# A change to a kernel

A Trainium2 kernel in Tile for eight cores. Each change is traced through the code before it is run; then its result is given, and at the end why.

## The inputs

From the reference program:

~~~python
D_MODEL = 1024
BATCH = 1
SEQ = 2048
DEPTH = 1
CHUNK = 64
EPS = 1e-6
NEG = -1e30
A_HEADS = 8
A_KV_HEADS = 2
A_HEAD_DIM = 64
A_WINDOW = 128
A_WIN_CHUNKS = A_WINDOW // CHUNK
B_HEADS = 8
B_HEAD_DIM = 64
B_KV_RANK = 128
IDX_HEADS = 8
IDX_DIM = 64
TOPK_MAX = 256
Q_BLOCK = 128
REL_BUCKETS = 32
REL_MAX_DIST = 128
N_BIAS_HEADS = A_HEADS + B_HEADS
D_FF = ((-(-8 * D_MODEL // 3)) + 255) // 256 * 256
A_Q_W = A_HEADS * A_HEAD_DIM
A_KV_W = A_KV_HEADS * A_HEAD_DIM
B_Q_W = B_HEADS * B_HEAD_DIM
IDX_Q_W = IDX_HEADS * IDX_DIM
SPLITS = [A_Q_W, A_KV_W, A_KV_W, B_Q_W, B_KV_RANK, IDX_Q_W, IDX_DIM, IDX_HEADS, D_MODEL, D_MODEL]
D_IN = sum(SPLITS)
kernel_name = "hybrid_swa_sink_dsa_gated_trunk"
_drawn_inputs = setup_float32
def setup_float32(seed: int = 0) -> dict:
    key = jax.random.key(0)
    ks = jax.random.split(key, 20)
    f32 = jnp.float32
    def nrm(k, shape, scale):
        return jax.random.normal(k, shape, f32) * scale
    def gain(k, shape):
        return 1.0 + 0.02 * jax.random.normal(k, shape, f32)
    return {
        "x": jax.random.normal(ks[0], (BATCH, SEQ, D_MODEL), f32),
        "norm1_g": gain(ks[1], (DEPTH, D_MODEL)),
        "w_in": nrm(ks[2], (DEPTH, D_MODEL, D_IN), D_MODEL ** -0.5),
        "rel_bias": nrm(ks[3], (REL_BUCKETS, N_BIAS_HEADS), 0.5),
        "sinks": nrm(ks[4], (DEPTH, A_HEADS), 0.5),
        "kv_norm_g": gain(ks[5], (DEPTH, B_KV_RANK)),
        "w_uk": nrm(ks[6], (DEPTH, B_KV_RANK, B_HEAD_DIM), B_KV_RANK ** -0.5),
        "w_uv": nrm(ks[7], (DEPTH, B_KV_RANK, B_HEAD_DIM), B_KV_RANK ** -0.5),
        "w_branch_a": nrm(ks[8], (DEPTH, A_Q_W, D_MODEL), A_Q_W ** -0.5),
        "w_branch_b": nrm(ks[9], (DEPTH, B_Q_W, D_MODEL), B_Q_W ** -0.5),
        "w_out": nrm(ks[10], (DEPTH, D_MODEL, D_MODEL), D_MODEL ** -0.5),
        "norm2_g": gain(ks[11], (DEPTH, D_MODEL)),
        "w_ffn_gate": nrm(ks[12], (DEPTH, D_MODEL, D_FF), D_MODEL ** -0.5),
        "w_ffn_up": nrm(ks[13], (DEPTH, D_MODEL, D_FF), D_MODEL ** -0.5),
        "w_ffn_down": nrm(ks[14], (DEPTH, D_FF, D_MODEL), D_FF ** -0.5),
        "norm_f_g": gain(ks[15], (D_MODEL,)),
    }
def setup_float32(seed=0):
    import zlib
    import numpy as np
    out = dict(_drawn_inputs(seed))
    spreads = {}
    factors = {'norm1_g': 5.125, 'sinks': 8.0, 'kv_norm_g': 8.0, 'norm2_g': 3.851, 'norm_f_g': 2.862}
    for name, (base, spread) in spreads.items():
        noise = np.random.default_rng([zlib.crc32(name.encode()), seed]).standard_normal(out[name].shape)
        drawn = base * np.exp(spread * noise) if base else spread * noise
        out[name] = __import__('jax').numpy.asarray(drawn.astype(out[name].dtype))
    for name, factor in factors.items():
        out[name] = (out[name] * factor).astype(out[name].dtype)
    return out
def setup_inputs():
    return {k: jnp.asarray(v).astype(jnp.bfloat16) for k, v in setup_float32(0).items()}
~~~

## The kernel

This version passes the check below. Parts that the changes do not touch are left out, as marked.

~~~python
import concourse.bass as bass
from concourse import mybir
from concourse.masks import make_identity
from concourse.replica_groups import get_cc_xor_peer_info
F32 = mybir.dt.float32
BF = mybir.dt.bfloat16
FR = mybir.dt.float32r
AF = mybir.ActivationFunctionType
OP = mybir.AluOpType
AX = mybir.AxisListType.X
P = 128
D = 1024
KT = 8
DFF = 2816
NF = 22
EPS = 1e-6
NEG = -1e30
GROUPS = [list(range(8))]
SEGS = [(15, 0, 165), (14, 165, 192), (13, 192, 210), (12, 210, 224), (11, 224, 233), (10, 233, 240),
        (9, 240, 244), (8, 244, 248), (7, 248, 249), (6, 249, 250), (5, 250, 251), (4, 251, 252),
        (3, 252, 253), (2, 253, 254), (1, 254, 255), (0, 255, 256), (17, 256, 257), (18, 257, 258),
        (19, 258, 259), (20, 259, 260), (21, 260, 261), (22, 261, 262), (23, 262, 263), (24, 263, 267),
        (25, 267, 271), (26, 271, 278), (27, 278, 287), (28, 287, 301), (29, 301, 319), (30, 319, 346),
        (31, 346, 383)]
ROWW = 384
LAST = (0, 1, 6, 7, 2, 3, 4, 5)
BYDMA = 6
KF = 6
KA = 5
HAIR = 2.0 ** -20
DVE_COUNT = 11 * P
def input_shard_spec():
    return {}
def bcast_rows(ap1d, n=P):
    return ap1d.unsqueeze(0).partition_broadcast(n) if False else ap1d.unsqueeze(0).to_broadcast([n, ap1d.shape[0]])
class K:
    def __init__(self, tc, ins, outs):
        self.tc, self.nc, self.ins, self.outs = tc, tc.nc, ins, outs
        self.wdma = self.nc.sync
        self.pb, self.rb = 3, 2
    def rstd_of(self, sb, junk, src, n, name, behind=None):
        nc = self.nc
        ms = sb.tile([P, 1], F32, tag="sm_" + name + "a", bufs=2, name="ms")
        sq = nc.scalar.activation(junk, src, AF.Square, scale=float(n) ** -0.5, accum_out=ms[:])
        if behind:
            self.after(sq, behind)
        rs = sb.tile([P, 1], F32, tag="sm_" + name + "b", bufs=2, name="rs")
        nc.gpsimd.tensor_scalar(ms[:], ms[:], EPS, None, OP.add)
        self.rsop = nc.gpsimd.tensor_tensor(rs[:], ms[:], self.mhalf[:, 0:1], OP.pow).ins.name
        return rs
    def norm_h(self, sb, x, rs, hbf, hlo, c0):
        nc = self.nc
        h = sb.tile([P, D], F32, tag="r", bufs=self.rb, name="h")
        nc.vector.scalar_tensor_tensor(h[:], x, rs[:], self.g1b[:], OP.mult, OP.mult)
        self.to_cols(h[:], hbf, hlo, c0)
    def to_cols(self, h, hbf, hlo, c0):
        nc = self.nc
        for half in range(2):
            ps = self.ps.tile([P, 512], F32, tag="tp", bufs=2, name="pst")
# ... lines 60 to 62 left out
            v = ps[:].rearrange("p (k c) -> p k c", k=4)
            dst = hbf[:, half * 4:half * 4 + 4, c0:c0 + P]
            self.nop = nc.scalar.copy(dst, v).ins.name
            if hlo is None:
                continue
            nc.vector.tensor_tensor(hlo[:, half * 4:half * 4 + 4, c0:c0 + P], v, dst, OP.subtract)
    def krhs(self, kt, prow, b0, nb, hl=None):
        s0 = 15 - b0
        e = s0 - nb
        bs = slice(b0, b0 + nb) if b0 < 8 else slice(s0, e if e >= 0 else None, -1)
        cs = slice(0, P) if b0 < 8 else slice(P, 2 * P)
        return kt[prow, bs, cs] if hl is None else kt[prow, bs, hl, cs]
    def kblk(self, kt, prow, b):
        return kt[prow, b, 0:P] if b < 8 else kt[prow, 15 - b, P:2 * P]
    def vblk(self, b):
        return self.vg[:, b, 0:64] if b < 8 else self.vg[:, 15 - b, 64:128]
    def prologue(self):
        nc, tc, ins, per, ps = self.nc, self.tc, self.ins, self.per, self.ps
# ... lines 81 to 84 left out
        self.g1b = pro.tile([P, D], BF, name="g1b")
        nc.scalar.dma_start(out=self.g1b[:], in_=bcast_rows(ins["norm1_g"][0]))
        pid = nc.partition_id()
        self.pid = pid
        tab = pro.tile([16, 32], BF, name="tab")
        wI = pro.tile([P, KT, 720], BF, name="wI")
        kvg = pro.tile([P, 1], BF, name="kvg")
        wuk = pro.tile([P, 64], BF, name="wuk")
        wuv = pro.tile([P, 64], BF, name="wuv")
        xh = pro.tile([P, D], BF, name="xh")
        sk = pro.tile([P, 8], BF, name="sk")
        self.W = [per.tile([P, 4096], BF, name=f"W{i}") for i in range(4)]
        self.R = [per.tile([P, 4096], BF, name=f"R{i}") for i in range(3)]
        self.wi = 0
        self.xt = [per.tile([P, D], BF, name=f"x{t}") for t in range(2)]
        with tc.manual_schedule(engines={mybir.EngineType.SP}):
            for t in range(2):
                off = pid * P if t == 0 else (15 - pid) * P
                nc.sync.dma_start(out=self.xt[t][:], in_=ins["x"][0, bass.ds(off, P), :])
            nc.sync.dma_start(out=wI[:, 0:4, 8:720], in_=win[:, 0:4, 1280:1992])
            nc.sync.dma_start(out=wI[:, 4:8, 8:720], in_=win[:, 4:8, 1280:1992])
            nc.sync.dma_start(out=xh[0:64], in_=ins["x"][0, bass.ds(((pid * 2 + 31) & 31) * 64, 64), :])
            nc.sync.dma_start(out=xh[64:128], in_=ins["x"][0, bass.ds((15 - pid) * P - 64, 64), :])
            nc.sync.dma_start(out=kvg[:], in_=ins["kv_norm_g"][0].unsqueeze(1))
            nc.sync.dma_start(out=wuk[:], in_=ins["w_uk"][0])
            nc.sync.dma_start(out=wuv[:], in_=ins["w_uv"][0])
            with nc.allow_non_contiguous_dma("tiny table"):
                nc.sync.dma_start(out=tab[:], in_=ins["rel_bias"].rearrange("b h -> h b"))
            nc.sync.dma_start(out=sk[:], in_=bcast_rows(ins["sinks"][0]))
            self.wbq, self.waq, self.wkv = self.wcols(768, 512), self.wcols(0, 512), self.wcols(512, 256)
        self.g2b = per.tile([P, D], BF, name="g2b")
        self.gfb = per.tile([P, D], BF, name="gfb")
        self.kiT = per.tile([P, 8, 2, 256], BF, name="kiT")
        self.kbT = per.tile([P, 8, 256], FR, name="kbT")
        self.vg = per.tile([P, 8, P], BF, name="vg")
        pk1 = pro.tile([P, 2, 256], BF, name="pk1")
        pk2 = pro.tile([P, 256], FR, name="pk2")
        pv = pro.tile([P, P], BF, name="pv")
        self.mhalf = per.tile([P, 2], F32, name="mhalf")
        nc.vector.memset(self.mhalf[:], -0.5)
        warm = pro.tile([P, 1], F32, name="warm")
        with tc.high_priority():
            nc.scalar.activation(warm[:], self.mhalf[:, 0:1], AF.Square)
        self.idf = per.tile([P, P], F32, name="idf")
        self.idb = per.tile([P, P], BF, name="idb")
        self.accA = per.tile([P, 1024], F32, name="accA")
        self.accB = per.tile([P, 2048], F32, name="accB")
        hbf = per.tile([P, KT, 2 * P], BF, name="hbf")
        hlo = per.tile([P, KT, 2 * P], BF, name="hlo")
        self.hbf, self.hlo = hbf, hlo
        HL = (hbf, hlo)
        wukr = pro.tile([P, 2, 64], FR, name="wukr")
        wuvr = pro.tile([P, 64], FR, name="wuvr")
        kvgf = pro.tile([P, 1], F32, name="kvgf")
        latT = pro.tile([P, 256], FR, name="latT")
        self.hh = per.tile([P, KT, P], BF, name="hh")
        self.wq = per.tile([P, 16], F32, name="wq")
        self.it8 = per.tile([P, 8], F32, name="it8")
        self.sink = per.tile([P, 8], F32, name="sink")
        self.nsink = per.tile([P, 8], F32, name="nsink")
        self.lm = [per.tile([P, 2048], F32, name=f"lm{i}")[:] for i in range(2)]
        POOL = {mybir.EngineType.Pool}
        with tc.manual_schedule(engines=POOL):
            make_identity(nc, self.idf[:])
            nc.gpsimd.iota(self.accB[:], pattern=[[1, 2048]], base=0, channel_multiplier=0,
                           allow_small_or_imprecise_dtypes=True)
            nc.vector.tensor_copy(self.idb[:], self.idf[:])
            wu = ps.tile([P, 512], F32, tag="o", bufs=1, name="wu")
# ... lines 153 to 155 left out
            for i, x in enumerate(self.xt):
                junk = pro.tile([P, D], BF, tag="p", bufs=2, name="junk")
# ... lines 158 to 161 left out
            junk = pro.tile([P, D], BF, tag="p", bufs=2, name="junk")
            rss.append(self.rstd_of(pro, junk[:], xh[:], D, "n12", tdone))
            nc.gpsimd.tensor_copy(wI[:, :, 0:8], wI[:, :, 712:720])
            nc.gpsimd.tensor_scalar(self.accB[:], self.accB[:], -1e-33, 0.0, OP.mult, OP.add)
            nc.gpsimd.tensor_copy(self.accA[:], self.accB[:, :1024])
            nc.gpsimd.tensor_copy(kvgf[:], kvg[:])
            for c in range(2):
                nc.gpsimd.tensor_copy(wukr[:, c], wuk[:])
            nc.gpsimd.tensor_copy(wuvr[:], wuv[:])
            p1 = ps.tile([P, 512], F32, tag="ix", bufs=self.ixb, name="p1")
            i = 0
# ... lines 173 to 180 left out
            p2 = ps.tile([P, 2, 256], F32, tag="tp", bufs=2, name="p2")
# ... lines 182 to 188 left out
            with tc.collective(replica_groups=GROUPS, shared_outs=[self.kiT[:], self.kbT[:], self.vg[:]], sems=3) as cc:
                rv0, rv1, rv2 = cc.sems
                inc0 = cc.remote_dma_broadcast_einops(self.kiT[:], pk1[:], remote_sem=rv0, repeat="R p h f -> S p R h f")
                latn = pro.tile([P, 2, P], F32, name="latn")
                ms = pro.tile([P, 2], F32, name="msl")
                rs = pro.tile([P, 2], F32, name="rsl")
                for t in range(2):
                    junk = pro.tile([P, P], BF, tag="junk2", bufs=2, name="junk2")
                    nc.scalar.activation(junk[:], p2[:, t, 8:136], AF.Square, scale=128.0 ** -0.5, accum_out=ms[:, t:t + 1])
                nc.gpsimd.tensor_scalar(ms[:], ms[:], EPS, None, OP.add)
                nc.gpsimd.tensor_tensor(rs[:], ms[:], self.mhalf[:], OP.pow)
                for t in range(2):
                    nc.vector.tensor_scalar(latn[:, t], p2[:, t, 8:136], rs[:, t:t + 1], None, OP.mult)
                p3 = ps.tile([P, 512], F32, tag="tp", bufs=2, name="p3")
                for t in range(2):
# ... lines 204 to 206 left out
                p4 = ps.tile([P, 512], F32, tag="tp", bufs=2, name="p4")
                nc.tensor.matmul(p4[:, :256], wukr[:].rearrange("p a b -> p (a b)"), latT[:], start=True, stop=True)
                nc.scalar.copy(pk2[:], p4[:, :256])
                p5 = ps.tile([P, 512], F32, tag="tp", bufs=2, name="p5")
                for t in range(2):
                    nc.tensor.matmul(p5[:, t * 64:(t + 1) * 64], latT[:, t * P:(t + 1) * P], wuvr[:], start=True, stop=True)
                nc.vector.tensor_copy(pv[:], p5[:, :P])
                inc1 = cc.remote_dma_broadcast_einops(self.kbT[:], pk2[:], remote_sem=rv1, repeat="R p f -> S p R f")
                inc2 = cc.remote_dma_broadcast_einops(self.vg[:], pv[:], remote_sem=rv2, repeat="R p f -> S p R f")
                self.sent = cc.last_trigger.ins.name
                cc.wait_inc(rv0, inc0, acquire=[self.kiT[:]])
                cc.wait_inc(rv1, inc1, acquire=[self.kbT[:]])
                cc.wait_inc(rv2, inc2, acquire=[self.vg[:]])
            self.iqT = [per.tile([P, 2, 2, 256], BF, name=f"iqT{c2}") for c2 in range(2)]
            self.ri, self.pi, self.later = 0, 0, []
# ... lines 222 to 224 left out
            self.tg = per.tile([P, 16, 256], BF, name="tg")
            self.hx = self.tg[:].rearrange("p a b -> p (a b)").bitcast(F32)[:, 0:D]
            self.after(nc.vector.scalar_tensor_tensor(self.hx, xh[:], rss[2][:], self.g1b[:], OP.mult, OP.mult), kdone)
            self.M0 = per.tile([P, 1], F32, name="M0")
            nc.gpsimd.tensor_copy(self.sink[:], sk[:])
            nc.gpsimd.tensor_scalar(self.nsink[:], self.sink[:], -1.0, 0.0, OP.mult, OP.add)
            it8i = pro.tile([P, 8], mybir.dt.int32, name="it8i")
            nc.gpsimd.iota(it8i[:], pattern=[[1, 8]], base=0, channel_multiplier=0)
            nc.gpsimd.tensor_copy(self.it8[:], it8i[:])
            rowd = nc.dram_tensor("rowd", [2, 8, ROWW], BF)
            row = pro.tile([16, ROWW], F32, name="row")
            nc.gpsimd.memset(row[:, 383:384], 0.0)
            for b, s, e in SEGS:
                nc.gpsimd.tensor_copy(row[:, 383 - e:383 - s], tab[:, b:b + 1].to_broadcast([16, e - s]))
            rowa = pro.tile([16, ROWW], BF, name="rowa")
            nc.gpsimd.tensor_copy(rowa[:], row[:])
            c15 = pro.tile([16, 1], F32, name="c15")
            nc.gpsimd.tensor_copy(c15[:], tab[:, 15:16])
            rowb = pro.tile([16, ROWW], BF, name="rowb")
            nc.gpsimd.tensor_tensor(rowb[:], row[:], c15[:].to_broadcast([16, ROWW]), OP.subtract)
            nc.sync.dma_start(out=rowd[0], in_=rowa[0:8])
            nc.sync.dma_start(out=rowd[1], in_=rowb[8:16])
            self.row_ap = rowd[0, 0, 0:1]
        pro_cm.__exit__(None, None, None)
    def bias_tables(self, sb):
        nc = self.nc
        rvs = []
        for off, w in ((0, 192), (8 * ROWW, 256)):
            rv_ = sb.tile([P, 8, w], BF, name=f"rv{w}")
            nc.sync.dma_start(out=rv_[:], in_=bass.AP(self.row_ap.tensor, self.row_ap.offset + off,
                                                      [[1, P], [ROWW, 8], [1, w]]))
            rvs.append(rv_)
        nc.gpsimd.memset(rvs[0][0:64, :, 0:64], NEG)
        nc.gpsimd.memset(rvs[0][64:128, :, 128:192], NEG)
        self.biasA = rvs[0][:, :, ::-1]
        self.nbB = rvs[1][:, :, ::-1]
    def after(self, op, name):
        self.tc.add_manual_dep(op.ins, name,
                               mybir.DependencyInfo(mybir.DependencyClass.Sync, mybir.DependencyReason.DATA),
                               reason="order by hand")
    def after_send(self, load):
        self.after(load, self.sent)
    def iq_proj(self, w, c2):
        nc = self.nc
        for c in range(2):
            pq = self.ps.tile([P, 512], F32, tag="ix", bufs=self.ixb, name="pq")
            i = 0
            for H in (self.hbf, self.hlo):
                for k in range(KT):
                    nc.tensor.matmul(pq[:, :256], w[:, k, c * P:(c + 1) * P], H[:, k, :], start=i == 0, stop=i == 15)
                    i += 1
            nc.scalar.copy(self.iqT[c2][:, c, 0], pq[:, :256])
            nc.vector.tensor_tensor(self.iqT[c2][:, c, 1], pq[:, :256], self.iqT[c2][:, c, 0], OP.subtract)
    def wtile(self, parts):
        w = self.W[self.wi % len(self.W)]
        self.wi += 1
        for (view, src) in parts:
            self.wdma.dma_start(out=view(w), in_=src)
        return w
    def wcols(self, c0, n):
        w = self.wtile([(lambda w: w[:, :8 * n].rearrange("p (k c) -> p k c", k=8), self.win[:, :, c0:c0 + n])])
        return w[:, :8 * n].rearrange("p (k c) -> p k c", k=8)
    def wrows(self, src, k0, nk):
        v = src.rearrange("(k p) c -> p k c", p=P)
        w = self.wtile([(lambda w: w[:, :nk * 1024].rearrange("p (k c) -> p k c", k=nk), v[:, k0:k0 + nk, :])])
        return w[:, :nk * 1024].rearrange("p (k c) -> p k c", k=nk)
    def idx(self, t, b0, b1, hps=range(4), later=None):
        nc = self.nc
        acc = self.accA if t == 0 else self.accB
        for hp in hps:
            self.ri += 1
            r = self.lm[self.ri % 2].rearrange("p (e c) -> p e c", e=2)
            for g0 in range(b0, b1, 4):
# ... lines 298 to 301 left out
                px = [self.ps.tile([P, 512], F32, tag=tag, bufs=bufs, name="ix") for _ in range(2)]
                for i, (qh, kh) in enumerate(((0, 0), (0, 1), (1, 0))):
                    for e in range(2):
                        pr = slice(64 * e, 64 * e + 64)
                        nc.tensor.matmul(px[e][:, :w], self.iqT[hp // 2][pr, hp % 2, qh, t * P:(t + 1) * P],
                                         self.krhs(self.kiT, pr, g0, nb, kh), start=i == 0, stop=i == 2)
# ... lines 308 to 310 left out
            def add(hp=hp, r=r, cuts=((b0, bm), (bm, b1)) if b1 - b0 > 1 else ((b0, b1),)):
                for e in range(2):
                    h = hp * 2 + e
                    for c0, c1 in cuts:
                        a = acc[:, c0 * P:c1 * P]
                        nc.vector.scalar_tensor_tensor(a, r[:, e, (c0 - b0) * P:(c1 - b0) * P],
                                                       self.wq[:, t * 8 + h:t * 8 + h + 1], a, OP.mult, OP.add)
            if later is None:
                add()
            else:
                later.append(add)
    def topk(self, sb, tiles):
# ... lines 323 to 326 left out
        for t, bl, acc in tiles:
            n = (bl + 1) * P
            mb = (self.iqT[0][:].rearrange("p a b c -> p (a b c)")[:, :n] if t == 0 else
                  sb.tile([P, n], BF, tag=f"mb{t}", bufs=1, name="mb")[:])
# ... lines 331 to 337 left out
            else:
                jk, u = kb[:, 0:n], sb.tile([P, 2048], BF, tag="p", bufs=self.pb, name="u")[:, :n]
            S.append((t, n, acc, mb, jk, u))
        def s1(t, nm):
            return sb.tile([P, 1], F32, tag=f"k{t}{nm}", bufs=2, name=nm)
# ... lines 343 to 352 left out
        def bisect(lo0, width, iters, act):
# ... lines 354 to 384 left out
            return cand
        lo = bisect(-1.0, 2.0, 9, [t for t, *_ in S if t == 0 and len(S) > 1])
        for t, n, acc, mb, jk, u in S:
            rM2, nf = s1(t, "rM2"), s1(t, "nf")
# ... lines 389 to 401 left out
        for t, n, acc, mb, jk, u in S:
            z = self.lm[t][:, :n]
            v.scalar_tensor_tensor(z, jk, NEG, acc, OP.mult, OP.add)
            z8s[t] = sb.tile([P, 8], F32, tag="z8", bufs=2, name="z8")
            v.max(z8s[t][:], z)
        for t, n, acc, mb, jk, u in S:
# ... lines 408 to 410 left out
            oh = sb.tile([P, 8], F32, tag="oh", bufs=2, name="oh")
            v.tensor_scalar(oh[:], self.it8[:], rk[:], None, OP.is_equal)
            oz = sb.tile([P, 8], F32, tag="oz", bufs=2, name="oz")
# ... lines 414 to 418 left out
    def hold(self, op):
        if self.held:
            self.after(op, self.held)
            self.held = None
    def attn(self, sb, t, bl, mb, *fill):
# ... lines 424 to 431 left out
        else:
            ring = [self.lm[0], self.lm[1], self.kiT[:].rearrange("p a b c -> p (a b c)").bitcast(F32),
                    self.accB[:]]
        (nc.gpsimd if t else nc.vector).tensor_tensor(mn[:, :, :nw], self.nbB[:, :, 256 - nw:],
                                mb[:, n - nw:].unsqueeze(1).to_broadcast([P, 8, nw]), OP.add)
        den = sb.tile([P, 8], F32, tag="den", bufs=2, name="den")
        po = self.ps.tile([P, 512], F32, tag="o", bufs=1, name="po")
# ... lines 439 to 442 left out
        def qk(hp, ga, gb):
            pss = [self.ps.tile([P, 512], F32, tag="ix", bufs=self.ixb, name="lx") for _ in range(2)]
            cuts = sorted({ga, gb} | ({8} if ga < 8 < gb else set()))
            for a, b in zip(cuts[:-1], cuts[1:]):
                for e in range(2):
                    pr = slice(64 * e, 64 * e + 64)
                    nc.tensor.matmul(pss[e][:, (a - ga) * P:(b - ga) * P], self.bqT[pr, hp, t * P:(t + 1) * P],
                                     self.krhs(self.kbT, pr, a, b - a), start=True, stop=True)
            for e in range(2):
                h = hp * 2 + e
                in1 = mn[:, h, :nw] if ga == near0 else mb[:, ga * P:gb * P]
                nm = sb.tile([P, 1], F32, tag=f"nm{e}", bufs=3, name="nm")
# ... lines 455 to 458 left out
                if gb == bl + 1:
                    ps_[h] = p = sb.tile([P, 2048], BF, tag="p", bufs=self.pb, name="p")
                    exps[h] = nc.scalar.activation(p[:, :n], lms[h][:, :n], AF.Exp, bias=nm[:], scale=-1.0,
                                                   accum_out=den[:, h:h + 1]).ins.name
                    pTs[h] = pT = sb.tile([P, 16, P], BF, tag="pT4", bufs=3, name="pT")
                    if h < BYDMA:
                        nc.sync.dma_start_transpose(out=pT[:, :bl + 1, :], in_=p[:, :n])
        def trans(h, g0):
            nb = min(8, bl + 1 - g0)
            tp = self.ps.tile([P, 8, P], BF, tag="tp", bufs=2, name="tp")
            for j in range(nb):
                nc.tensor.transpose(tp[:, j], ps_[h][:, (g0 + j) * P:(g0 + j + 1) * P], self.idb[:])
            if h % 2:
                nc.vector.tensor_copy(pTs[h][:, g0:g0 + nb], tp[:, :nb])
            else:
                nc.scalar.copy(pTs[h][:, g0:g0 + nb], tp[:, :nb])
        def beside(h):
            self.held = exps[h]
            for _ in range(fill[1]):
                next(fill[0], None)
            self.held = None
        def pv(h, g0):
            for b in range(g0, min(g0 + 8, bl + 1)):
                nc.tensor.matmul(po[:, h * 64:h * 64 + 64], pTs[h][:, b], self.vblk(b), start=b == 0, stop=b == bl)
        for hp in range(5):
# ... lines 484 to 491 left out
            seq = sorted([((i + 0.5) / len(front), 0, f) for i, f in enumerate(front)] +
                         [((i + 0.6) / len(back), 1, f) for i, f in enumerate(back)], key=lambda e: e[:2])
            for _, _, (fn, *args) in seq:
                fn(*args)
        for _ in fill[0]:
            pass
        rd = sb.tile([P, 8], F32, tag="rd", bufs=2, name="rd")
        nc.vector.reciprocal(rd[:], den[:])
        self.finish_o(sb, po, rd, self.obT[:, :, t * P:(t + 1) * P])
    def finish_o(self, sb, po, rd, dst, behind=None):
        nc = self.nc
        o = sb.tile([P, 8, 64], BF, tag="onat", bufs=2, name="onat")
        op = nc.vector.tensor_tensor(o[:], po[:].rearrange("p (h d) -> p h d", h=8),
                                     rd[:].unsqueeze(2).to_broadcast([P, 8, 64]), OP.mult)
        if behind:
            self.after(op, behind)
        tp = self.ps.tile([P, 8, P], BF, tag="tp", bufs=2, name="tpo")
        of = o[:].rearrange("p h d -> p (h d)")
        for j in range(4):
            nc.tensor.transpose(tp[:, j], of[:, j * P:(j + 1) * P], self.idb[:])
        nc.scalar.copy(dst, tp[:, :4])
    def proj(self, sb, r):
        nc, ps = self.nc, self.ps
        HL = (self.hbf, self.hlo)
        hh = self.hh
        waq, wkv, wbq = self.waq, self.wkv, self.wbq
        self.bqT = sb.tile([P, 4, 256], FR, tag="bqT", bufs=1, name="bqT")
        aqT = sb.tile([P, 4, 256], FR, tag="t4", bufs=1, name="aqT")
        for w, dst, XS in ((wbq, self.bqT, HL), (waq, aqT, HL[:1])):
            for c2 in range(2):
                pq = ps.tile([P, 512], F32, tag="mm", bufs=self.mmb, name="pq2")
                for c_ in range(2):
                    c = c2 * 2 + c_
                    i = 0
                    for H in XS:
                        for k in range(KT):
                            nc.tensor.matmul(pq[:, c_ * 256:c_ * 256 + 256], w[:, k, c * P:(c + 1) * P], H[:, k, :],
                                             start=i == 0, stop=i == 8 * len(XS) - 1)
                            i += 1
                nc.scalar.activation(dst[:, c2 * 2:c2 * 2 + 2, :], pq[:].rearrange("p (a b) -> p a b", a=2), AF.Copy, scale=0.125)
        self.aqT = aqT
        self.akd = []
        for g in range(2):
            pk = ps.tile([P, 512], F32, tag="mm", bufs=self.mmb, name="pk")
# ... lines 536 to 540 left out
            ak = sb.tile([P, 2, 192], FR, tag=f"akd{g}", bufs=1, name="akd")
# ... lines 542 to 544 left out
        pv = ps.tile([P, 512], F32, tag="mm", bufs=self.mmb, name="pv2")
# ... lines 546 to 549 left out
        self.av = sb.tile([P, 3, P], BF, tag="av", bufs=1, name="av")
        nc.scalar.copy(self.av[:], pv[:, :384].rearrange("p (a b) -> p a b", a=3))
    def gates(self, sb, cs):
        nc, ps = self.nc, self.ps
        for c in cs:
            w = self.wcols(1992 + c * 512, 512)
            for b2 in range(2):
                pg = ps.tile([P, 512], F32, tag="mm", bufs=self.mmb, name="pg")
                for b_ in range(2):
                    b = b2 * 2 + b_
                    for k in range(KT):
                        self.hold(nc.tensor.matmul(pg[:, b_ * 256:b_ * 256 + 256], w[:, k, b * P:(b + 1) * P],
                                                   self.hbf[:, k, :], start=k == 0, stop=k == 7))
                        if k == 3 or k == 7 and b_ == 0:
                            yield
                j = c * 4 + b2 * 2
                with self.tc.high_priority():
                    nc.scalar.activation(self.tg[:, j:j + 2, :], pg[:].rearrange("p (a b) -> p a b", a=2), AF.Tanh, scale=0.5)
                yield
    def mixa(self, sb, t, r):
        nc = self.nc
        first = r == 0 and t == 0
        j0 = 64 if first else 0
        w = 192 - j0
        den = sb.tile([P, 8], F32, tag="dena", bufs=2, name="dena")
        nm = sb.tile([P, 8], F32, tag="nma", bufs=2, name="nma")
        pall = sb.tile([P, 2048], BF, tag="p", bufs=self.pb, name="pa")[:, :1536].rearrange("p (h c) -> p h c", h=8)
        for g in range(2):
            px = [self.ps.tile([P, 512], F32, tag="ix", bufs=self.ixb, name="px") for _ in range(2)]
            for i in range(2):
                for e in range(2):
                    h = g * 4 + i * 2 + e
                    pr = slice(64 * e, 64 * e + 64)
                    nc.tensor.matmul(px[e][:, i * 192:i * 192 + w], self.aqT[pr, h // 2, t * P:(t + 1) * P],
                                     self.akd[g][pr, t, j0:], start=True, stop=True)
            lm = sb.tile([P, 2, 384], F32, tag="r", bufs=self.rb, name="lma")
# ... lines 586 to 594 left out
        es = sb.tile([P, 8], F32, tag="es", bufs=2, name="es")
# ... lines 596 to 598 left out
        rd = sb.tile([P, 8], F32, tag="rda", bufs=2, name="rda")
        nc.vector.reciprocal(rd[:], den[:])
        behind = yield
        po = self.ps.tile([P, 512], F32, tag="o", bufs=1, name="poa")
        tp = self.ps.tile([P, 8, P], BF, tag="tp", bufs=2, name="tpa")
        for h in range(8):
            nc.tensor.transpose(tp[:, h], pall[:, h, 64:192], self.idb[:])
        pT = sb.tile([P, 16, P], BF, tag="pT4", bufs=3, name="pTa")[:, :8]
        nc.scalar.copy(pT[:], tp[:])
        hr = slice(64 * t, 64 * t + 64)
        if not first:
            tph = self.ps.tile([P, 8, P], BF, tag="tp", bufs=2, name="tph")
            for h in range(8):
                nc.tensor.transpose(tph[hr, h], pall[:, h, 0:64], self.idb[:])
            pTh = sb.tile([P, 16, P], BF, tag="pT4", bufs=3, name="pTh")[:, :8]
# ... lines 614 to 622 left out
    def resident(self):
        ins = self.ins
        wb = ins["w_branch_b"][0].rearrange("(k p) c -> p k c", p=P)
        wo = ins["w_out"][0].rearrange("(k p) c -> p k c", p=P)
        self.pre = [r[:].rearrange("p (k c) -> p k c", k=4) for r in self.R]
        for r, src in zip(self.pre, (wb, wo[:, 0:4], wo[:, 4:8])):
            self.nc.sync.dma_start(out=r, in_=src)
    def branch_a(self):
        nc = self.nc
        w = self.wrows(self.ins["w_branch_a"][0], 0, 4)
        for b2 in range(4):
            pm = self.ps.tile([P, 512], F32, tag="mm", bufs=self.mmb, name="pma")
# ... lines 635 to 642 left out
    def wffn(self, c):
        cs = slice(c * 256, c * 256 + 256)
        wg = self.ins["w_ffn_gate"][0].rearrange("(k p) c -> p k c", p=P)
        wu = self.ins["w_ffn_up"][0].rearrange("(k p) c -> p k c", p=P)
        w = self.wtile([
            (lambda w: w[:].rearrange("p (k c) -> p k c", k=8)[:, :, 0:256], wg[:, :, cs]),
            (lambda w: w[:].rearrange("p (k c) -> p k c", k=8)[:, :, 256:512], wu[:, :, cs])])
        return w[:].rearrange("p (k c) -> p k c", k=8)
    def mix(self, sb, t, x1):
        nc, ps = self.nc, self.ps
        wb, *wo = self.pre
        ts_ = slice(t * P, (t + 1) * P)
        mT = sb.tile([P, 8, P], BF, name="mT")
        for half in range(2):
            pm = ps.tile([P, 512], F32, tag="mm", bufs=self.mmb, name="pm")
            for j in range(4):
                b = half * 4 + j
                for k in range(4):
                    self.hold(nc.tensor.matmul(pm[:, j * P:(j + 1) * P], wb[:, k, b * P:(b + 1) * P],
                                               self.obT[:, k, ts_], start=k == 0, stop=k == 3))
            bs = slice(half * 4, half * 4 + 4)
            m = sb.tile([P, 4, P], F32, tag="r", bufs=self.rb, name="m")
            nc.vector.scalar_tensor_tensor(m[:], self.tg[:, 8 + half * 4:12 + half * 4, ts_], 1.0,
# ... lines 666 to 668 left out
        for c in range(2):
            pm = ps.tile([P, 512], F32, tag="mm", bufs=self.mmb, name="pm1")
            for k in range(8):
                self.hold(nc.tensor.matmul(pm[:], mT[:, k], wo[k // 4][:, k % 4, c * 512:(c + 1) * 512],
                                           start=k == 0, stop=k == 7))
            nc.vector.scalar_tensor_tensor(x1[:, c * 512:(c + 1) * 512], pm[:], 0.5,
                                           self.xt[t][:, c * 512:(c + 1) * 512], OP.mult, OP.add)
            yield
        h2 = self.iqT[1][:].rearrange("p a b c -> p (a b c)")
        rs = self.rstd_of(sb, h2, x1, D, "n2")
        nc.vector.scalar_tensor_tensor(h2, x1, rs[:], self.g2b[:], OP.mult, OP.mult)
        tp = ps.tile([P, 8, P], BF, tag="mm", bufs=self.mmb, name="tp2")
        for k in range(8):
            nc.tensor.transpose(tp[:, k], h2[:, k * P:(k + 1) * P], self.idb[:])
        nc.scalar.copy(self.h2T[:, :, ts_], tp[:])
        yield
    def ffn_unit(self, sb, c, t, tag="mm"):
        nc = self.nc
        wv = self.wchunk(c)
        ts_ = slice(t * P, (t + 1) * P)
        pf = self.ps.tile([P, 4, P], F32, tag=tag, bufs=self.mmb if tag == "mm" else 2, name="pfu")
        for q in range(4):
            for k in range(8):
                self.hold(nc.tensor.matmul(pf[:, q], wv[:, k, q * P:(q + 1) * P], self.h2T[:, k, ts_],
                                           start=k == 0, stop=k == 7))
            if q == 1:
                tt = sb.tile([P, 2, P], F32, tag="fu", bufs=2, name="fu")
                nc.scalar.activation(tt[:], pf[:, 0:2], AF.Tanh, scale=0.5)
                yield
        nc.vector.scalar_tensor_tensor(tt[:], tt[:], 1.0, pf[:, 0:2], OP.add, OP.mult)
        nc.vector.tensor_tensor(self.ffx(t, c), tt[:], pf[:, 2:4], OP.mult)
        yield
    def wchunk(self, c):
        if c not in self.fw:
            self.fw[c] = self.wffn(c)
        return self.fw[c]
    def ffx(self, t, c):
        if t == 0 and c < KF:
            return self.hbf[:].rearrange("p k c -> p (k c)").rearrange("p (f c) -> p f c", c=P)[:, c * 2:c * 2 + 2]
        return self.ffT[:, c * 2:c * 2 + 2, t * P:(t + 1) * P]
    def tail(self, sb):
        nc, ps, ins = self.nc, self.ps, self.ins
        h2T = self.h2T
        x1 = [self.accA[:], self.accB[:, 0:D]]
        self.held = None
        self.wdma = nc.sync
        for _ in self.mix(sb, 1, x1[1]):
            pass
        for c in range(KA, KF):
            for _ in self.ffn_unit(sb, c, 0, "tp"):
                pass
        for y in self.yg + [self.yr]:
            self.after(nc.gpsimd.memset(y[:], 0.0), self.rsop)
        self.ffT = ffT = sb.tile([P, NF, 256], BF, name="ffT")
        for c in range(KF, NF // 2):
            wv = self.wchunk(c)
            tag, bufs = ("mm", self.mmb) if (c - KF) % 2 else ("ix", self.ixb)
            pf = [ps.tile([P, 512], F32, tag=tag, bufs=bufs, name="pf") for _ in range(2)]
            for q in ((0, P), (P, 2 * P)) if c < KF + 2 else ((0, 2 * P),):
                for gu in range(2):
                    for j in range(2):
                        for k in range(8):
                            nc.tensor.matmul(pf[gu][:, j * 256 + q[0]:j * 256 + q[1]],
                                             wv[:, k, gu * 256 + j * P:gu * 256 + (j + 1) * P],
                                             h2T[:, k, q[0]:q[1]], start=k == 0, stop=k == 7)
            tt = sb.tile([P, 512], F32, tag="ft", bufs=2, name="ft")
            nc.scalar.activation(tt[:], pf[0][:], AF.Tanh, scale=0.5)
            nc.vector.scalar_tensor_tensor(tt[:], tt[:], 1.0, pf[0][:], OP.add, OP.mult)
            nc.vector.tensor_tensor(ffT[:, c * 2:c * 2 + 2, :], tt[:].rearrange("p (a b) -> p a b", a=2),
                                    pf[1][:].rearrange("p (a b) -> p a b", a=2), OP.mult)
        for c in range(KF):
            self.fw.pop(c, None)
            for _ in self.ffn_unit(sb, c, 1):
                pass
        wd = [self.wrows(ins["w_ffn_down"][0], c * 4, 4 if c < 5 else 2) for c in range(6)]
        with self.tc.collective(replica_groups=GROUPS, shared_outs=[y[:] for y in self.yg] + [self.yr[:]], sems=9) as cc:
            self.down(sb, wd, x1[0])
            self.send(cc, [(self.yg[0], slice(0, D), self.yo[0][:], 8)])
            self.nc.sync.dma_start(out=self.outs[0][0, 0:D, :].rearrange("(b p) c -> p b c", p=P), in_=self.yg[0][:])
            self.down_last(sb, cc, wd, x1[1])
    def down_cols(self, t, wd, x1, ms, cs, tag="ix"):
        nc = self.nc
        pd = self.ps.tile([P, 512], F32, tag=tag, bufs=self.ixb, name="pd")[:, :cs.stop - cs.start]
        for f in range(NF):
            nc.tensor.matmul(pd, self.ffx(t, f // 2)[:, f % 2], wd[f // 4][:, f % 4, cs], start=f == 0, stop=f == NF - 1)
        nc.vector.scalar_tensor_tensor(x1[:, cs], pd, 0.5, x1[:, cs], OP.mult, OP.add)
        junk = self.iqT[1][:].rearrange("p a b c -> p (a b c)")
        nc.scalar.activation(junk[:, cs], x1[:, cs], AF.Square, scale=D ** -0.5, accum_out=ms)
    def down(self, sb, wd, x1):
        nc = self.nc
        ms = sb.tile([P, 2], F32, name="ms2")
        for c in range(2):
            cs = slice(c * 512, c * 512 + 512)
            self.down_cols(0, wd, x1, ms[:, c:c + 1], cs)
            nc.vector.tensor_tensor(x1[:, cs], x1[:, cs], self.gfb[:, cs], OP.mult)
        mt = sb.tile([P, 1], F32, name="mt2")
        nc.vector.scalar_tensor_tensor(mt[:], ms[:, 0:1], EPS, ms[:, 1:2], OP.add, OP.add)
        rs = sb.tile([P, 1], F32, name="rs2")
        nc.gpsimd.tensor_tensor(rs[:], mt[:], self.mhalf[:, 0:1], OP.pow)
        nc.scalar.activation(self.yo[0][:, 0:384], x1[:, 0:384], AF.Copy, scale=rs[:])
        nc.vector.tensor_scalar(self.yo[0][:, 384:], x1[:, 384:], rs[:], None, OP.mult)
    def down_last(self, sb, cc, wd, x1):
        nc = self.nc
        ms = sb.tile([P, 3], F32, name="ms3")
        mt = sb.tile([P, 2], F32, name="mt3")
        rs = sb.tile([P, 1], F32, name="rs3")
        for i, (c0, c1) in enumerate(((0, 512), (512, 768), (768, D))):
            cs = slice(c0, c1)
            self.down_cols(1, wd, x1, ms[:, i:i + 1], cs)
            nc.vector.tensor_tensor(self.yo[1][:, cs], x1[:, cs], self.gfb[:, cs], OP.mult)
            if i == 1:
                nc.vector.scalar_tensor_tensor(mt[:, 0:1], ms[:, 0:1], EPS, ms[:, 1:2], OP.add, OP.add)
            if i < 2:
                self.send(cc, [(self.yg[1], cs, self.yo[1][:, cs], None)])
        nc.vector.tensor_tensor(mt[:, 1:2], mt[:, 0:1], ms[:, 2:3], OP.add)
        self.send(cc, [(self.yg[1], cs, self.yo[1][:, cs], None), (self.yr, slice(0, 1), rs[:], None)], 4,
                  lambda: nc.gpsimd.tensor_tensor(rs[:], mt[:, 1:2], self.mhalf[:, 0:1], OP.pow))
        with self.tc.If(self.pid == 0):
            for i in LAST:
                y, f = self.yg[1][:, i, :], self.yr[:, i, :]
                nc.vector.tensor_scalar(y[:, 0:704], y[:, 0:704], f, None, OP.mult)
                nc.scalar.activation(y[:, 704:], y[:, 704:], AF.Copy, scale=f)
                nc.sync.dma_start(out=self.outs[0][0, (15 - i) * P:(16 - i) * P, :], in_=y)
    def send(self, cc, parts, wait=0, factor=None):
        for arm in self.tc.SwitchCoreId([mybir.EngineType.Pool], n=128):
            rank = arm.logical % 8
            to = get_cc_xor_peer_info(arm.logical, rank)
            for dst, cs, src, sem in parts:
                if factor and dst is self.yr:
                    factor()
                cc.remote_dma(dst[:, rank, cs], src, remote_sem=cc.sems[rank if sem is None else sem], pid=to.peer_pid,
                              routing_id=to.peer_routing_id, dma_engine_mask=to.peer_dma_mask)
            if rank == 0:
                incs = [get_cc_xor_peer_info(arm.logical + i, i).peer_dma_mask.bit_count() for i in range(8)]
                if parts[0][3] is not None:
                    cc.wait_inc(cc.sems[8], sum(incs), acquire=[self.yg[0][:]])
                for i in LAST if wait else ():
                    cc.wait_inc(cc.sems[i], incs[i] * wait, acquire=[self.yg[1][:, i, :], self.yr[:, i, :]])
    def run(self):
        nc, tc = self.nc, self.tc
        self.ixb, self.mmb = 3, 2
        with tc.sbuf_pool(name="per", bufs=1) as per, tc.psum_pool(name="ps", bufs=1) as ps:
            self.per, self.ps = per, ps
            self.prologue()
            self.oaT = per.tile([P, 4, 256], BF, name="oaT")
            self.obT = per.tile([P, 4, 256], BF, name="obT")
            self.h2T = per.tile([P, 8, 256], BF, name="h2T")
            self.yo = [per.tile([P, D], BF, name=f"yo{t}") for t in range(2)]
            with tc.sbuf_pool(name="mid", bufs=1) as mid:
                self.bias_tables(mid)
                self.after_send(nc.sync.dma_start(out=self.g2b[:], in_=bcast_rows(self.ins["norm2_g"][0])))
                self.after_send(nc.sync.dma_start(out=self.gfb[:], in_=bcast_rows(self.ins["norm_f_g"][:])))
                for r in tc.Switch(self.pid, 8):
                    self.arm(r)
            with tc.sbuf_pool(name="tail", bufs=1) as sb:
                self.yg = [sb.tile([P, 8, D], BF, name=f"yg{t}") for t in range(2)]
                self.yr = sb.tile([P, 8, 1], F32, name="yr")
                self.W = self.W + [l.bitcast(BF) for l in self.lm] + self.R
                self.wi = 4
                self.tail(sb)
    def arm(self, r):
        tc = self.tc
        bA, bB = r, 15 - r
        self.wi = 3
        with tc.sbuf_pool(name=f"arm{r}", bufs=1) as sb:
            self.ri, self.pi = 4, 8
            for add in self.later:
                add()
            self.nc.vector.tensor_reduce(self.M0[:], self.accB[:, 0:1024], AX, OP.max, apply_absolute_value=True)
            if bA >= 2:
                self.idx(0, 0, bA + 1)
            if bB >= 8:
                self.idx(1, 8, bB + 1)
            self.to_cols(self.hx, self.hh, None, 0)
            self.proj(sb, r)
            mb = self.topk(sb, [(0, bA, self.accA[:, :(bA + 1) * P]), (1, bB, self.accB[:, :(bB + 1) * P])])
            parts = [self.mixa(sb, t, r) for t in range(2)]
            for p in parts:
                next(p)
            parts[0].send(self.lastred)
            parts[1].send(self.maskop[0 if bA >= 2 else 1])
            self.held = None
            for _ in self.gates(sb, (0, 1, 2, 3)):
                pass
            self.resident()
            self.fw = {}
            self.wdma = self.nc.gpsimd
            def beside_b():
                yield from self.mix(sb, 0, self.accA[:])
                for c in range(KA):
                    yield from self.ffn_unit(sb, c, 0)
            self.attn(sb, 0, bA, mb[0], self.branch_a(), 1)
            self.attn(sb, 1, bB, mb[1], beside_b(), 2)
            for c in range(KA, KA + 4):
                self.wchunk(c)
def kernel(tc, ins, outs):
    K(tc, ins, outs).run()
~~~

## The check

Each version is built for the chip and then run in the instruction-level simulator with its race detector on. The run must end, and the outputs must be finite and agree with the reference within bounds. A version can fail by a data race, a semaphore race, a deadlock, NaN or inf, wrong values, a read of memory that it has not written, or a refusal by the build. The simulator fills memory that was never written with NaN and refuses most reads of bytes that still belong to an earlier tile. Tile gives a tile its slot at its first write; tiles of one tag take their slots in the order in which the code first writes them, while other ready work may be reordered; a deadlock over slots is found when the kernel is built.

## Change 1, to the kernel above

~~~diff
--- before.py
+++ after.py
@@ -717,7 +717,7 @@
         for c in range(KA, KF):
             for _ in self.ffn_unit(sb, c, 0, "tp"):
                 pass
-        for y in self.yg + [self.yr]:
+        for y in self.yg:
             self.after(nc.gpsimd.memset(y[:], 0.0), self.rsop)
         self.ffT = ffT = sb.tile([P, NF, 256], BF, name="ffT")
         for c in range(KF, NF // 2):
@@ -741,7 +741,7 @@
             for _ in self.ffn_unit(sb, c, 1):
                 pass
         wd = [self.wrows(ins["w_ffn_down"][0], c * 4, 4 if c < 5 else 2) for c in range(6)]
-        with self.tc.collective(replica_groups=GROUPS, shared_outs=[y[:] for y in self.yg] + [self.yr[:]], sems=9) as cc:
+        with self.tc.collective(replica_groups=GROUPS, shared_outs=[y[:] for y in self.yg], sems=9) as cc:
             self.down(sb, wd, x1[0])
             self.send(cc, [(self.yg[0], slice(0, D), self.yo[0][:], 8)])
             self.nc.sync.dma_start(out=self.outs[0][0, 0:D, :].rearrange("(b p) c -> p b c", p=P), in_=self.yg[0][:])
@@ -771,7 +771,7 @@
         nc = self.nc
         ms = sb.tile([P, 3], F32, name="ms3")
         mt = sb.tile([P, 2], F32, name="mt3")
-        rs = sb.tile([P, 1], F32, name="rs3")
+        rs = self.yo[1][:, D:D + 2].bitcast(F32)
         for i, (c0, c1) in enumerate(((0, 512), (512, 768), (768, D))):
             cs = slice(c0, c1)
             self.down_cols(1, wd, x1, ms[:, i:i + 1], cs)
@@ -781,21 +781,20 @@
             if i < 2:
                 self.send(cc, [(self.yg[1], cs, self.yo[1][:, cs], None)])
         nc.vector.tensor_tensor(mt[:, 1:2], mt[:, 0:1], ms[:, 2:3], OP.add)
-        self.send(cc, [(self.yg[1], cs, self.yo[1][:, cs], None), (self.yr, slice(0, 1), rs[:], None)], 4,
-                  lambda: nc.gpsimd.tensor_tensor(rs[:], mt[:, 1:2], self.mhalf[:, 0:1], OP.pow))
+        nc.gpsimd.tensor_tensor(rs, mt[:, 1:2], self.mhalf[:, 0:1], OP.pow)
+        cs = slice(cs.start, D + 2)
+        self.send(cc, [(self.yg[1], cs, self.yo[1][:, cs], None)], 3)
         with self.tc.If(self.pid == 0):
             for i in LAST:
-                y, f = self.yg[1][:, i, :], self.yr[:, i, :]
+                y, f = self.yg[1][:, i, :D], self.yg[1][:, i, D:D + 2].bitcast(F32)
                 nc.vector.tensor_scalar(y[:, 0:704], y[:, 0:704], f, None, OP.mult)
                 nc.scalar.activation(y[:, 704:], y[:, 704:], AF.Copy, scale=f)
                 nc.sync.dma_start(out=self.outs[0][0, (15 - i) * P:(16 - i) * P, :], in_=y)
-    def send(self, cc, parts, wait=0, factor=None):
+    def send(self, cc, parts, wait=0):
         for arm in self.tc.SwitchCoreId([mybir.EngineType.Pool], n=128):
             rank = arm.logical % 8
             to = get_cc_xor_peer_info(arm.logical, rank)
             for dst, cs, src, sem in parts:
-                if factor and dst is self.yr:
-                    factor()
                 cc.remote_dma(dst[:, rank, cs], src, remote_sem=cc.sems[rank if sem is None else sem], pid=to.peer_pid,
                               routing_id=to.peer_routing_id, dma_engine_mask=to.peer_dma_mask)
             if rank == 0:
@@ -803,7 +802,7 @@
                 if parts[0][3] is not None:
                     cc.wait_inc(cc.sems[8], sum(incs), acquire=[self.yg[0][:]])
                 for i in LAST if wait else ():
-                    cc.wait_inc(cc.sems[i], incs[i] * wait, acquire=[self.yg[1][:, i, :], self.yr[:, i, :]])
+                    cc.wait_inc(cc.sems[i], incs[i] * wait, acquire=[self.yg[1][:, i, :]])
     def run(self):
         nc, tc = self.nc, self.tc
         self.ixb, self.mmb = 3, 2
@@ -813,7 +812,7 @@
             self.oaT = per.tile([P, 4, 256], BF, name="oaT")
             self.obT = per.tile([P, 4, 256], BF, name="obT")
             self.h2T = per.tile([P, 8, 256], BF, name="h2T")
-            self.yo = [per.tile([P, D], BF, name=f"yo{t}") for t in range(2)]
+            self.yo = [per.tile([P, D + 16 * t], BF, name=f"yo{t}") for t in range(2)]
             with tc.sbuf_pool(name="mid", bufs=1) as mid:
                 self.bias_tables(mid)
                 self.after_send(nc.sync.dma_start(out=self.g2b[:], in_=bcast_rows(self.ins["norm2_g"][0])))
@@ -821,8 +820,7 @@
                 for r in tc.Switch(self.pid, 8):
                     self.arm(r)
             with tc.sbuf_pool(name="tail", bufs=1) as sb:
-                self.yg = [sb.tile([P, 8, D], BF, name=f"yg{t}") for t in range(2)]
-                self.yr = sb.tile([P, 8, 1], F32, name="yr")
+                self.yg = [sb.tile([P, 8, D + 16 * t], BF, name=f"yg{t}") for t in range(2)]
                 self.W = self.W + [l.bitcast(BF) for l in self.lm] + self.R
                 self.wi = 4
                 self.tail(sb)
~~~

### Trace

1. The diff, hunk by hunk.
   - `tail`, memset loop: `yr` leaves the zeroing and only `self.yg` is filled.
   - `tail`, collective: `self.yr[:]` leaves `shared_outs`; `sems=9` stays.
   - `down_last`: `rs` becomes `self.yo[1][:, D:D + 2].bitcast(F32)`.
   - `down_last`, last send: the `pow` moves ahead of `send`, `cs` becomes 768 to 1026, `yr` leaves the parts, and `wait` goes from 4 to 3.
   - Final `If`: `y` is `yg[1][:, i, :D]`, and `f` is columns 1024 to 1026 seen as F32.
   - `send`: `factor` goes, and the acquire covers `yg[1]` only.
   - `run`: `yo[1]` is 1040 columns wide, `yg[1]` is `[P, 8, 1040]`, and `yr` is gone.

2. Shapes and alignment. `yo[1]` has 1040 bf16 columns, which is 2080 bytes per partition. Columns 1024 and 1025 are bytes 2048 to 2051, one F32 word, so `rs` is `[P, 1]`. Slot i of `yg[1]` starts at byte 2080·i, and its factor at 2080·i + 2048: 2048 for i = 0, 8368 for i = 3, 16608 for i = 7. All are multiples of 4, and the last word ends at 16612 of 16640. The Trainium skill's SBUF page asks that an operand start at a multiple of its element size, and each F32 view does. The row of 2080 bytes is whole in F32 words (520), so the partition step converts exactly too.

3. Is every byte sent by the last DMA written first? It reads columns 768 to 1025 of `yo[1]`. In the third loop trip, `nc.vector.tensor_tensor(self.yo[1][:, cs], ...)` writes 768 to 1023. `nc.gpsimd.tensor_tensor(rs, mt[:, 1:2], self.mhalf[:, 0:1], OP.pow)` writes 1024 and 1025. Columns 1026 to 1039 are neither written nor sent. The first two sends cover 0 to 511 and 512 to 767. No unwritten byte is read.

4. Slice bookkeeping. After the loop `cs` is `slice(768, 1024)`; `cs = slice(cs.start, D + 2)` makes it `slice(768, 1026)`. Both `dst[:, rank, cs]` and `self.yo[1][:, cs]` use it, so source and destination are `[P, 258]` in bf16. With equal dtypes there is no cast, and the F32 word travels as two 16-bit halves into the same two columns that the receiver views as F32. The word is reassembled unchanged.

5. Could a half-word be taken for NaN on the way? The low half of an F32 can carry bits that read as a bf16 NaN, about once in 256 values. The copy moves bytes and computes nothing, and no compute instruction reads these columns as bf16: `y` stops at `:D`. Both consumers take the F32 view, whose value is a finite reciprocal root of a positive mean. Only a check on raw DMA elements would object, and no printed line shows one. This remains a residual risk.

6. The operands of the `pow`. `mt[:, 1:2]` is written by `nc.vector.tensor_tensor(mt[:, 1:2], mt[:, 0:1], ms[:, 2:3], OP.add)`. `mt[:, 0:1]` comes from trip i = 1, with EPS added, and `ms[:, 2:3]` from the third `down_cols`. All are SBUF, so GpSimd may touch them. The output is F32 and no accumulator is involved.

7. Is the send ordered after the `pow`? Both the compute and the DMA issue sit on Pool, and issue order alone would not cover it. The write and the read are on the same tile `yo[1]` with overlapping columns 1024 and 1025, through a view of that tile, so the tracked read-after-write dependency carries a semaphore. The DVE write of 768 to 1023 is tracked in the same way. Earlier sends still reading 0 to 767 touch disjoint bytes.

8. Has anything been lost by moving the `pow` out of the switch arm? It ran once per executed arm and now runs once before the arms. It needs only DVE and ScalarE results of this core, and none of those wait on the last send. No waiting cycle forms; the column DMA merely leaves later.

9. Semaphore counts. Rank i's DMAs from `down_last` carry sem `None`, so they raise `cc.sems[i]` on the receiving core. There are three sends, each with one part: 0 to 512, 512 to 768 and 768 to 1026. Their total is 3·`incs[i]`, and the wait is `incs[i] * wait` with `wait` 3. The old total had a fourth DMA for `yr`, matching 4. The three DMAs share a semaphore, and the Trainium skill's DMA page warns that an intermediate count may mix completions. Here the wait is for the whole sum, which only all three can reach. `sems[8]` still belongs to `yg[0]` alone.

10. The receiver. For each i in `LAST`, `acquire=[self.yg[1][:, i, :]]` covers all 1040 columns, including the factor word that the third DMA brings. The `tensor_scalar` then writes columns 0 to 703 and the `activation` writes 704 to 1023, both in place; neither writes 1024 or 1025, so `f` is not overwritten between its two readers. The two writes are disjoint. The store reads `y` after both through the tracked tile, and `y` is `[P, 1024]`, matching 128 output rows.

11. The memset and the other users. `memset(y[:], 0.0)` covers the widened tile and is a write under the same name before the collective opens. With `yr` gone, a search of the printed code leaves no use of it: the parts, the acquire, the memset, `shared_outs`, the test in `send`, the allocation and the `If` have all changed. The first-half send still uses `self.yo[0][:]` with 1024 columns into `yg[0]`, and `16 * t` is 0 there.

12. Space. `per` grows by 32 bytes and `tail` by 256 bytes, less `yr` and `rs3`. The growth is small, and the arm pools' total cannot be formed because lines of `attn` and `topk` are left out.

13. Weighing. Counts, widths, offsets and producers all agree. The riskiest new access is the F32 read of `yg[1][:, i, D:D+2]`, closed by the `incs[i] * 3` wait with the whole-slot acquire. What remains is a raw-element check on the moved halves, or some limit on the view. The forecast is a pass.

Verdict before the run: it passes the check (chance of passing: 79 in 100).

### Result

The version produced NaN or inf.

~~~text
concourse.bass_interp.WorkerFailure: Worker process crashed during simulation: 1 (exit code 1)
Worker 1 raised bass_rust.NonfiniteError: yo1_573 has 1 nan elements, 0.0030281007751937986%
~~~

## Trying a fix

Step 5 names this fault as its risk: on worker 1 one `yo1_573` element of 33024, the third send's 128 × 258, is NaN as bf16. The repair gives `cc.remote_dma` F32 views of the same bytes; `send` serves all parts, and each word's upper half is finite.

~~~diff
--- before.py
+++ after.py
@@ -796,5 +796,6 @@
             to = get_cc_xor_peer_info(arm.logical, rank)
             for dst, cs, src, sem in parts:
-                cc.remote_dma(dst[:, rank, cs], src, remote_sem=cc.sems[rank if sem is None else sem], pid=to.peer_pid,
+                cc.remote_dma(dst[:, rank, cs].bitcast(F32), src.bitcast(F32),
+                              remote_sem=cc.sems[rank if sem is None else sem], pid=to.peer_pid,
                               routing_id=to.peer_routing_id, dma_engine_mask=to.peer_dma_mask)
             if rank == 0:
~~~

Every sent slice starts at an even column and has an even width, and the rows of 1024 or 1040 columns are whole words. A word made of two finite bf16 values has a finite exponent, and the factor is a true F32, so no NaN can appear. DMA counts, bytes and semaphores stay. The new risk is a refusal of the view on the ranked destination, or a later fault in the receiver that was never reached. Both look small. Chance of passing: 86 in 100.

The patched version passed the check.

The run confirms that the F32 views build and that no non-finite element is met; the patched version was not run on a chip. The patch moves the same bytes under the same waits, so it quiets the check while the program does the same as before. It gives up no overlap and no part of the change. Only the third `yg[1]` send needed it; the views on the other sends were not tested apart.

## Why change 1 failed

The message does not state the deciding rule, that a DMA's source elements are tested for finiteness in the view's dtype. Its percentage fits the bf16 view, and the repair, which changes only the dtype of the two views, bears the rule out. The low half of the factor is mantissa bits; when the eight in bf16's exponent place are all ones, it reads as NaN or inf.

Before the change, `rs` was an F32 tile and went as a part of its own into the F32 tile `yr`, so no F32 word was read as two bf16 elements.

On a chip only the checker objects: source and destination share a dtype, so nothing casts, and the Trainium skill's DMA page describes the ordinary DMA copy as a memcpy.

The trace in hindsight. Step 5 reached the place and closed it wrongly. It gave the rate, "about once in 256 values", and then left the matter as "a residual risk" because no printed line shows a check on raw DMA elements. The check lists NaN or inf among the ways in which a version fails and does not confine it to the outputs, so such a test could not be set aside.

The rate was never multiplied out. `rs` has 128 words on each of eight cores, 1024 in all, so about 4 non-finite halves are expected if the low bits are roughly uniform, and a run with none would be rare. The printed `cs` to `D + 2` on a BF tile and the F32 `bitcast` were enough to see that.

Step 2 also miscounts: the factor of slot 3 starts at 2080·3 + 2048 = 8288, not 8368. It is still a multiple of 4, so the alignment conclusion holds. The widths of step 4 and the counts of step 9 recount correctly.

To carry over. When an F32 value is packed into a bf16 tile and sent by DMA, check the dtype of the view that the DMA reads, and multiply the chance of a NaN or inf half-word by the number of words sent over all cores.
